# Four-layer hybrid trunk with streamed weights split into high and low parts

A Trainium2 kernel in Tile, and a series of changes to it. Each change is traced through the code, then its result is given.

The kernel runs four layers (A, B, C, A) over 256 tokens and streams its weight units, 1024 values per partition, into four "wr" slots, all but the first through `load_units`. The scalar engine rounds each unit to a float32r high part (`hi_of`) and the vector engine forms the remainder (`lo_of`), after which TensorE accumulates the split products in PSUM. Generators started by `spawn` write their next piece of work at later calls of `tick`, so the Python code itself fixes the written order, and a closing loop adds "program order" edges. In the last layer the column blocks in `SEVEN` use seven products in place of eight. Some of their weight operands are sums, which `sums_of_quarters` computes during earlier layers through the single "xs" slot and stores in the DRAM tiles `sums`.

## The inputs

The reference program's inputs, by name, type and shape:

~~~text
x: float32 [1, 256, 1024]
norm_gain: float32 [4, 1024]
a_w_in: float32 [2, 1024, 6144]
a_v_gain: float32 [2, 2048]
a_w_s: float32 [2, 8, 128, 128]
a_b_s: float32 [2, 8, 128]
a_w_out: float32 [2, 2048, 1024]
b_w_in: float32 [1, 1024, 10240]
b_q_gain: float32 [1, 3, 128]
b_k_gain: float32 [1, 3, 128]
b_w_out: float32 [1, 1024, 1024]
c_w_in: float32 [1, 1024, 4096]
c_w_grp: float32 [1, 4, 512, 512]
c_scale: float32 [1, 2048]
c_w_out: float32 [1, 2048, 1024]
~~~

## The kernel

This version passes the check below. Parts that the changes do not touch are left out, as marked.

~~~python
import math
import numpy as np
import concourse.bass as bass
import concourse.tile as tile
from concourse import mybir
from concourse._compat import with_exitstack
from concourse.masks import make_identity
F32 = mybir.dt.float32
F32R = mybir.dt.float32r
BF16 = mybir.dt.bfloat16
AF = mybir.ActivationFunctionType
ALU = mybir.AluOpType
PSUM = bass.MemoryType.PSUM
P = 128
D = 1024
S = 256
KT = D // P
HALF = 512
DEPTH = 4
EPS = 1e-6
HD = 128
NHEAD = 8
NG = 3
DILATIONS = (1, 4, 16)
SPAN = 128
ROPE = 32
POOLS = (2, 4, 8, 16)
C_ORDER = (3, 2, 1, 0)
PAD = 16
SCALE = 1.0 / math.sqrt(HD)
NEG = -1.0e30
UNIT = 1024
RAW_BUFS = 4
W_BUFS = 7
AHEAD = 5
TAIL = 4
MIX_LAG = 4
LAST_LAG = 1
LAST_AHEAD = 3
WARM = 13
SEVEN = (1, 3)
FIRST_PARTS = 5
@with_exitstack
def hybrid_trunk_kernel(ctx, tc, x, wts, norm_gainT, a_v_gain, a_wsT, a_bsT, b_gl, b_gv, c_scaleT,
                        masks, rope, rcnt, out):
    nc = tc.nc
    n_units = wts.shape[0]
    cp = ctx.enter_context(tc.tile_pool(name="cp", bufs=1))
    wp = ctx.enter_context(tc.tile_pool(name="wp", bufs=1))
    ps = ctx.enter_context(tc.tile_pool(name="ps", bufs=1, space=PSUM))
    dp = ctx.enter_context(tc.tile_pool(name="dp", bufs=1, space=bass.MemoryType.DRAM))
    def pp(name):
        return ps.tile([P, HALF], F32, tag="pp", name=name, bufs=4)
    def trp(name):
        return ps.tile([P, HALF], F32, tag="tr", name=name, bufs=1)
    def atp(name):
        return ps.tile([P, HALF], F32, tag="at", name=name, bufs=3)
    def tiny(n, name, tag="t"):
        return cp.tile([P, n], F32, tag=f"{tag}{n}", name=name, bufs=8)
    def pair(pool, shape, tag, name, bufs):
        return (pool.tile(shape, F32R, tag=tag + "h", name=name + "h", bufs=bufs),
                pool.tile(shape, F32R, tag=tag + "l", name=name + "l", bufs=bufs))
# ... lines 63 to 66 left out
    def hi_of(hi, src):
        nc.scalar.activation(hi, src, AF.Copy)
    def lo_of(lo, src, hi):
        nc.vector.tensor_tensor(lo, src, hi.bitcast(F32), op=ALU.subtract)
    tasks = []
    now = [0]
    rms_due = [None]
    def spawn(gen, delay=0):
        if delay == 0:
            try:
                delay = next(gen)
            except StopIteration:
                return
        tasks.append([now[0] + delay, gen])
    def tick():
        now[0] += 1
        if rms_due[0] and rms_due[0][0] <= now[0]:
            rms_due[0][1]()
            rms_due[0] = None
        for e in list(tasks):
            if e[0] <= now[0]:
# ... lines 88 to 91 left out
    done = set()
    def need(key):
        n = 0
        while key not in done:
            tick()
            n += 1
            assert n < 1000, (key, sorted(map(str, done)), [(e[1].__name__, e[1].gi_frame.f_lineno) for e in tasks])
    raws = []
    units = []
    used = [0]
    loaded = [0]
    split = [0]
    seq = list(range(n_units))
    sums = {(n, j): dp.tile([4, P, UNIT], F32, name=f"sums{n}{j}") for n in SEVEN for j in range(2)}
    def seven_units(n):
        return n_units - 48 + 8 * n
    for n in reversed(SEVEN):
        z = seven_units(n)
        seq[z:z + 8] = [e[j] for e in (((n, 0, 0), (n, 0, 1)), (z, z + 1), (z + 6, z + 7), ((n, 3, 0), (n, 3, 1)),
                                       (z + 2, z + 3), ((n, 2, 0), (n, 2, 1)), ((n, 1, 0), (n, 1, 1)))
                        for j in range(2)]
    n_seq = len(seq)
    def load_units(n):
        while loaded[0] < min(n, n_seq):
            i = loaded[0]
            raw = wp.tile([P, 2, HALF], F32, tag="wr", name=f"wr{i}", bufs=RAW_BUFS)
            src = sums[seq[i][0], seq[i][2]][seq[i][1]] if isinstance(seq[i], tuple) else wts[seq[i]]
            nc.sync.dma_start(raw, src.rearrange("p (k n) -> p k n", n=HALF))
            raws.append(raw)
            loaded[0] += 1
    def sums_of_quarters(parts):
        for n, j, c in parts:
            z = seven_units(n) + j
            cs = slice(c * 256, (c + 1) * 256)
            q = cp.tile([P, 4, 256], F32, tag="xs", name=f"qs{n}{j}{c}", bufs=1)
            nc.sync.dma_start(q, wts[z:z + 8:2][:, :, cs].rearrange("i p c -> p i c"))
            yield 6
            for a, b in ((0, 2), (2, 3), (3, 0), (1, 3)):
                nc.vector.tensor_tensor(q[:, a], q[:, a], q[:, b], op=ALU.add)
            yield 3
            nc.sync.dma_start(sums[n, j][:, :, cs].rearrange("i p c -> p i c"), q)
            yield 4
    lowered = [0]
    def split_hi(n):
        while split[0] < min(n, n_seq):
            u = split[0]
            load_units(u + 1)
            hi, lo = pair(wp, [P, 2, HALF], "w", f"w{u}", W_BUFS)
            hi_of(hi, raws[u])
            units.append((hi, lo))
            split[0] += 1
    def split_units(n):
        split_hi(n)
        while lowered[0] < min(n, n_seq):
            u = lowered[0]
            lo_of(units[u][1], raws[u], units[u][0])
            lowered[0] += 1
            load_units(u + 1 + RAW_BUFS)
    def next_unit():
        u = used[0]
        used[0] += 1
        split_units(u + 1)
        return units[u]
    def step(i, ahead=AHEAD, due=True):
        if due:
            tick()
        if i % 2 == 0:
            split_hi(used[0] + ahead)
        else:
            split_units(used[0] + ahead)
    xx = cp.tile([P, 2, D], F32, tag="x", name="x")
    xt = [xx[:, t] for t in range(2)]
    ident = cp.tile([P, P], F32, tag="ident", name="ident")
    m05_row = cp.tile([P, 32], F32, tag="m05", name="m05")
    junk = cp.tile([P, HALF + 32], BF16, tag="junk", name="junk")[:, :HALF]
    hT = cp.tile([P, 2 * KT * S + 16], F32R, tag="hT", name="hT")
    gT = cp.tile([P, DEPTH, KT], F32, tag="gT", name="gT")
    kc_first = cp.tile([P, 3 * D], F32, tag="kc", name="kc0")
    def load_x(k0, k1):
        nc.sync.dma_start(xx[:, :, k0 * P:k1 * P], x.rearrange("(t p) c -> p t c", p=P)[:, :, k0 * P:k1 * P])
    raws.append(wp.tile([P, 2, HALF], F32, tag="wr", name="wr0", bufs=RAW_BUFS))
    loaded[0] += 1
    first_unit = wts[0].rearrange("p (k n) -> p k n", n=HALF)
    nc.scalar.dma_start(raws[0][:, 0], first_unit[:, 0])
    nc.scalar.dma_start(gT, norm_gainT)
    load_x(0, 2)
    nc.sync.dma_start(raws[0][:, 1], first_unit[:, 1])
    load_x(2, 4)
    load_units(2)
    load_x(4, 8)
    load_units(RAW_BUFS)
    nc.sync.dma_start(kc_first[:, :HALF], a_v_gain[0:1, :HALF].partition_broadcast(P))
    make_identity(nc, ident)
    m05 = m05_row[:, :4]
    nc.gpsimd.memset(m05_row[:, :8], -0.5)
    r_rows = [m05_row[:, 8 * t + 8:8 * t + 9] for t in range(2)]
    def late(layer):
        return layer == 0
    r_tok = [None, None]
    def h_parts(layer):
        o = 16 if layer in (0, DEPTH - 1) else 0
        return [hT[:, o + i * KT * S:o + (i + 1) * KT * S].rearrange("p (k s) -> p k s", s=S) for i in range(2)]
    hcur = [None, None]
    warm = atp("warm")
    for _ in range(WARM):
        nc.tensor.transpose(warm[:, :P], ident, ident)
    nc.scalar.activation(junk[:, :4], m05, AF.Square)
    def half_ss(t, n, ss):
        nc.scalar.activation(junk, xt[t][:, n * HALF:(n + 1) * HALF], AF.Square, scale=1.0 / 32.0,
                             accum_out=ss[:, n:n + 1])
    def norm_rms(layer, t, ss):
        ms = tiny(1, f"ms{layer}{t}")
        nc.vector.scalar_tensor_tensor(ms, ss[:, 0:1], EPS, ss[:, 1:2], op0=ALU.add, op1=ALU.add)
        r = r_rows[t] if late(layer) else tiny(1, f"r{layer}{t}")
        r_tok[t] = r
        nc.gpsimd.tensor_tensor(r, ms, m05[:, 0:1], op=ALU.pow)
        return r
    def norm_scale(layer, t, r):
        if late(layer):
            return xt[t].rearrange("p (n c) -> p n c", c=HALF)
        xs = cp.tile([P, 2, HALF], F32, tag="xs", name=f"xs{layer}{t}", bufs=1)
        for n in range(2):
            nc.vector.tensor_scalar(xs[:, n], xt[t][:, n * HALF:(n + 1) * HALF], r[:, 0:1], None, op0=ALU.mult)
        return xs
    def h_turn(layer, t, n, xs, bank):
        pt = bank(f"hp{layer}{t}{n}").rearrange("p (k c) -> p k c", c=P)
        for k in range(4):
            nc.tensor.transpose(pt[:, k], xs[:, n, k * P:(k + 1) * P], ident)
        return pt
    def h_high(layer, t, k, pt):
        nc.scalar.activation(h_parts(layer)[0][:, k, t * P:(t + 1) * P], pt[:, k % 4], AF.Copy,
                             scale=gT[:, layer, k:k + 1])
    def h_low(layer, t, k, pt):
        hTh, hTl = (a[:, k, t * P:(t + 1) * P] for a in h_parts(layer))
        nc.vector.scalar_tensor_tensor(hTl, pt[:, k % 4], gT[:, layer, k:k + 1], hTh.bitcast(F32), op0=ALU.mult,
                                       op1=ALU.subtract)
    def norm_transpose(layer, t, xs):
        pts = [h_turn(layer, t, n, xs, trp if n else atp) for n in range(2)]
        for k in range(KT):
            h_high(layer, t, k, pts[k // 4])
# ... lines 232 to 235 left out
    def norm_task(layer, t, ss):
        r = norm_rms(layer, t, ss[t])
        yield 1
        xs = norm_scale(layer, t, r)
        yield 3 - t
        for i in norm_transpose(layer, t, xs):
            if t == 0 and i == KT + 1:
                yield 1
            if t == 0 and i == KT + 3:
                spawn(norm_task(layer, 1, ss))
        done.add(("h", layer, t))
    def h_t(k, t):
        sl = slice(t * P, (t + 1) * P)
        return hcur[0][:, k, sl], hcur[1][:, k, sl]
    def h_all(k):
        return hcur[0][:, k, :], hcur[1][:, k, :]
    def proj_tok(name, skew=None):
        o = [pp(f"{name}_{t}") for t in range(2)]
        if skew is not None:
            ws = [next_unit() for j in range(4)]
            for t in range(2):
                need(("h", skew, t))
                for k in range(KT):
                    w = ws[k // 2]
                    mm3(o[t], h_t(k, t), (w[0][:, k % 2], w[1][:, k % 2]), k == 0, k == KT - 1)
                    if k % 2:
                        tick()
                        if t == 1:
                            split_units(used[0] + min(k // 2 + 1, W_BUFS - 4))
            return o
        for j in range(4):
            w = next_unit()
            for kk in range(2):
                k = 2 * j + kk
                for t in range(2):
                    mm3(o[t], h_t(k, t), (w[0][:, kk], w[1][:, kk]), k == 0, k == KT - 1)
                step(kk)
        return o
    def proj_first(name):
# ... lines 275 to 277 left out
        def turn(u):
            pts[u] = (trp if u == 3 else atp)(f"hp0{u}").rearrange("p (k t c) -> p k t c", t=2, c=P)
            for t in range(2):
                for k in range(2):
                    nc.tensor.transpose(pts[u][:, k, t], xt[t][:, (2 * u + k) * P:(2 * u + k + 1) * P], ident)
        def part(k):
            return pts[k // 2][:, k % 2].rearrange("p t c -> p (t c)"), gT[:, 0, k:k + 1]
        def high(k):
            pt, g = part(k)
            nc.scalar.activation(hh[:, k], pt, AF.Copy, scale=g)
        def low(k):
            pt, g = part(k)
            nc.vector.scalar_tensor_tensor(hl[:, k], pt, g, hh[:, k].bitcast(F32), op0=ALU.mult, op1=ALU.subtract)
        def w_pair(u):
            units.append(pair(wp, [P, 2, HALF], "w", f"w{u}", W_BUFS))
            split[0] += 1
        def w_high(u, kk):
            hi_of(units[u][0][:, kk], raws[u][:, kk])
        def w_low(u, kk):
            lo_of(units[u][1][:, kk], raws[u][:, kk], units[u][0][:, kk])
            if kk:
                lowered[0] += 1
                load_units(u + 1 + RAW_BUFS)
        def products(k):
            wh, wl = (a[:, k % 2] for a in units[k // 2])
            for t in range(2):
                for i, h in enumerate(h_t(k, t)):
                    nc.tensor.matmul(o[t], h, wh, start=k == 0 and i == 0, stop=False, skip_group_check=True)
            for t in range(2):
                nc.tensor.matmul(o[t], h_t(k, t)[0], wl, start=False, stop=k == KT - 1, skip_group_check=True)
        turn(0)
        turn(1)
        w_pair(0)
        high(0)
        high(1)
# ... lines 313 to 359 left out
    def proj_feat(name):
        o = [pp(f"{name}_{i}") for i in range(2)]
        for j in range(4):
            w = next_unit()
            for kk in range(2):
                k = 2 * j + kk
                for c in range(4):
                    sl = slice(c * P, (c + 1) * P)
                    mm3(o[c // 2][:, (c % 2) * S:(c % 2 + 1) * S], (w[0][:, kk, sl], w[1][:, kk, sl]),
                        h_all(k), k == 0 and c % 2 == 0, k == KT - 1)
                step(kk)
        return o
    def proj_out(layer, nkt, yT):
        acc = [[pp(f"wo{layer}_{t}{n}") for n in range(2)] for t in range(2)]
        jt = (nkt - TAIL) // 2
        for j in range(jt):
            for n in range(2):
                w = next_unit()
                for kk in range(2):
                    k = 2 * j + kk
                    for t in range(2):
                        mm3(acc[t][n], yT(k, t), (w[0][:, kk], w[1][:, kk]), k == 0, False)
                    step(kk, AHEAD if nkt == 16 else LAST_AHEAD)
        tail = [(j, n, next_unit()) for j in range(jt, nkt // 2) for n in range(2)]
        if nkt == 16:
            tail.sort(key=lambda e: e[1])
        ss = [tiny(2, f"ss{layer}_{t}") for t in range(2)]
        for t in range(2):
            for i, (j, n, w) in enumerate(tail):
                for kk in range(2):
                    k = 2 * j + kk
                    mm3(acc[t][n], yT(k, t), (w[0][:, kk], w[1][:, kk]), False, k == nkt - 1)
                if t == 0 and nkt == 16 and i == 0:
                    split_units(used[0] + 3)
                if t == 0 and nkt != 16 and i == 2:
                    split_units(used[0] + 1)
                    split_hi(used[0] + 3)
                if t == 1 and i == 0:
                    split_units(used[0] + 4)
                if j == nkt // 2 - 1:
# ... lines 400 to 403 left out
                    elif t == 0:
                        half_ss(t, n, ss[t])
                if layer < DEPTH - 1 and i == 3:
                    if t == 0:
                        split_units(used[0] + 2)
                        spawn(norm_task(layer + 1, 0, ss))
                        split_units(used[0] + 3)
                    else:
                        for n in range(2):
                            half_ss(1, n, ss[1])
                tick()
    def load_a(layer, j):
        kc = kc_first if layer == 0 else cp.tile([P, 3 * D], F32, tag="kc", name=f"kc{layer}")
        wsT = kc[:, 2 * D:].rearrange("p (g c) -> p g c", c=P)
        n0 = HALF if layer == 0 else 0
        nc.gpsimd.dma_start(kc[:, n0:2 * D], a_v_gain[j:j + 1, n0:].partition_broadcast(P))
        nc.gpsimd.dma_start(wsT, a_wsT[j])
        bsT = cp.tile([P, 24], F32, tag="bs", name=f"bs{layer}")[:, :8]
        nc.gpsimd.dma_start(bsT, a_bsT[:, j])
        for g in range(8):
            nc.gpsimd.affine_select(out=wsT[:, g], in_=wsT[:, g], pattern=[[1, P]], compare_op=ALU.is_ge,
                                    fill=0.0, base=0, channel_multiplier=-1)
        return kc, wsT, bsT
    def layer_a(layer, consts, pl, mid):
        hcur[:] = h_parts(layer)
        first = proj_first(f"v{layer}0") if layer == 0 else None
        kc, wsT, bsT = consts()
        def tmp(tag, name, bufs):
            return pl.tile([P, HALF], F32, tag=tag, name=name, bufs=bufs)
        vs = [tiny(8, f"vs{layer}{t}")[:, :4] for t in range(2)]
        v = []
        wsr = []
        def v_task(n, o):
            vh, vl = pair(pl, [P, 2, HALF], "v", f"v{layer}{n}", 5)
            v.append((vh, vl))
            vv = [tmp("vv", f"vv{layer}{n}{t}", 2) for t in range(2)]
            for t in range(2):
                nc.scalar.activation(junk, o[t], AF.Square, scale=r_tok[t][:, 0:1] if late(layer) else 1.0,
                                     accum_out=vs[t][:, n:n + 1])
                nc.vector.tensor_tensor(vv[t], o[t], kc[:, n * HALF:(n + 1) * HALF], op=ALU.mult)
            yield 1
            for t in range(2):
                hi_of(vh[:, t], vv[t])
            yield 1
            for t in range(2):
                lo_of(vl[:, t], vv[t], vh[:, t])
            done.add(("v", layer, n))
            if n < 3:
                return
            yield 1
            rs = []
            for t in range(2):
                ms = tiny(1, f"vms{layer}{t}")
                nc.vector.tensor_reduce(ms, vs[t], axis=mybir.AxisListType.X, op=ALU.add)
                me = tiny(1, f"vme{layer}{t}")
                nc.vector.tensor_scalar(me, ms, 1.0 / 2048.0, EPS, op0=ALU.mult, op1=ALU.add)
                r = tiny(1, f"vr{layer}{t}")
                nc.gpsimd.tensor_tensor(r, me, m05[:, 0:1], op=ALU.pow)
                if late(layer):
                    rr = tiny(1, f"vrr{layer}{t}")
                    nc.gpsimd.tensor_tensor(rr, r, r_tok[t], op=ALU.mult)
                    r = rr
                rs.append(r)
            for t in range(2):
                yield 1
                wh, wl = pair(pl, [P, 8, P], "wsr", f"wsr{layer}{t}", 2)
                nc.scalar.activation(wh, wsT, AF.Copy, scale=rs[t][:, 0:1])
                yield 1
                nc.vector.scalar_tensor_tensor(wl, wsT, rs[t][:, 0:1], wh.bitcast(F32), op0=ALU.mult,
                                               op1=ALU.subtract)
                wsr.append((wh, wl))
            done.add(("wsr", layer))
            mid()
        yT = []
        mxs = {}
        def mix_task(n):
            while ("wsr", layer) not in done or ("v", layer, n) not in done:
                yield 1
            mxs[n] = []
            for t in range(2):
                mx = atp(f"mx{layer}{n}{t}")
                for gg in range(2):
                    g = 2 * n + gg
                    sl = slice(gg * 256, (gg + 1) * 256)
                    mm3(mx[:, sl], (wsr[t][0][:, g], wsr[t][1][:, g]),
                        (v[n][0][:, t, sl], v[n][1][:, t, sl]), True, True)
                mxs[n].append(mx)
            done.add(("mx", layer, n))
        def y_task(n, up, us):
            while ("mx", layer, n) not in done:
                yield 1
            yh, yl = pair(pl, [P, 4, S], "v", f"y{layer}{n}", 5)
            yT.append((yh, yl))
            ys = []
            for t in range(2):
                y = tmp("yy", f"yy{layer}{n}{t}", 2)
                if late(layer):
                    nc.vector.scalar_tensor_tensor(us[t], up[t], r_tok[t][:, 0:1], us[t], op0=ALU.mult, op1=ALU.mult)
                else:
                    nc.vector.tensor_tensor(us[t], up[t], us[t], op=ALU.mult)
                for gg in range(2):
                    sl = slice(gg * 256, (gg + 1) * 256)
                    nc.vector.scalar_tensor_tensor(y[:, sl], mxs[n][t][:, sl], bsT[:, 2 * n + gg:2 * n + gg + 1],
                                                   us[t][:, sl], op0=ALU.add, op1=ALU.mult)
                ys.append(y)
            yield 2
            for t in range(2):
                sl = slice(t * P, (t + 1) * P)
                pt = trp(f"yp{layer}{n}{t}").rearrange("p (k c) -> p k c", c=P)
                for k in range(4):
                    nc.tensor.transpose(pt[:, k], ys[t][:, k * P:(k + 1) * P], ident)
                hi_of(yh[:, :, sl], pt)
                yield 1
                lo_of(yl[:, :, sl], pt, yh[:, :, sl])
                if t == 0:
                    yield 1
            done.add(("y", layer, n))
        if layer == DEPTH - 1:
            smh, sml = pair(pl, [P, 4, 4, P], "sm", f"sm{layer}", 1)
        def sums_task():
            q = {}
            for k, t in ((1, 1), (0, 1), (0, 0), (1, 0)):
                d = q[k, t] = tmp("sz", f"sq{layer}{k}{t}", 4).rearrange("p (k c) -> p k c", c=P)
                hh, hl = (a[:, 4 * k:4 * k + 4, t * P:(t + 1) * P].bitcast(F32) for a in hcur)
                nc.vector.tensor_tensor(d, hh, hl, op=ALU.add)
                yield 1
            a11, a12, a21, a22 = q[0, 0], q[1, 0], q[0, 1], q[1, 1]
            for i, (d, a, b, op) in enumerate(((a22, a21, a22, ALU.subtract), (a21, a11, a21, ALU.subtract),
                                               (a11, a22, a11, ALU.subtract), (a12, a12, a11, ALU.add))):
                nc.vector.tensor_tensor(d, a, b, op=op)
                hi_of(smh[:, i], d)
                yield 1
                lo_of(sml[:, i], d, smh[:, i])
                yield 1
            done.add(("sums", layer))
        S_A21_A22, S_A11_A21, S_REST, S_A12_REST = range(4)
        def seven_products(n):
            need(("sums", layer))
            def sm(i):
                return lambda k: (smh[:, i, k], sml[:, i, k])
            def product(o, a, first):
                for j in range(2):
                    w = next_unit()
                    for kk in range(2):
                        k = 2 * j + kk
                        mm3(o, a(k), (w[0][:, kk], w[1][:, kk]), first and k == 0, k == 3)
                        step(kk, due=kk == 1)
            def minus(o, name):
                d = tmp("vv", name, 2)
                nc.scalar.activation(d, o, AF.Copy, scale=-1.0)
                return d
            def keep(o, name):
                d = tmp("sz", name, 4)
                nc.scalar.activation(d, o, AF.Copy)
                return d
            r = {}
            def keep_task(key, how, o):
                r[key] = how(o, f"{key}{layer}{n}")
                yield 1
            zb = pp(f"zb{layer}{n}")
            product(zb, sm(S_A21_A22), True)
            spawn(keep_task("q5", keep, zb), 1)
            xb = pp(f"xb{layer}{n}")
            product(xb, lambda k: h_t(k, 0), True)
            spawn(keep_task("p1", keep, xb), 1)
            product(zb, sm(S_A12_REST), False)
            product(xb, sm(S_REST), False)
            spawn(keep_task("n2", minus, xb), 1)
            yb = pp(f"yb{layer}{n}")
            product(yb, lambda k: h_t(4 + k, 0), True)
            z0, u0 = r["p1"], r["n2"]
            def first_task():
                nc.vector.tensor_tensor(z0, yb, z0, op=ALU.add)
                nc.scalar.activation(z0, z0, AF.Silu)
                yield 1
                nc.vector.tensor_tensor(u0, zb, u0, op=ALU.add)
            spawn(first_task(), 1)
            spawn(mix_task(n), 2)
            product(xb, sm(S_A11_A21), False)
            spawn(keep_task("n3", minus, xb), 1)
            wb = pp(f"wb{layer}{n}")
            product(wb, lambda k: h_t(4 + k, 1), True)
            z1, u1 = r["n3"], r["q5"]
            def second_task():
                nc.vector.tensor_tensor(u1, u1, z1, op=ALU.add)
                nc.vector.tensor_tensor(z1, wb, z1, op=ALU.subtract)
                nc.scalar.activation(z1, z1, AF.Silu)
                yield 1
            spawn(second_task(), 1)
            spawn(y_task(n, (u0, u1), (z0, z1)), 2)
        for n in range(4):
            spawn(v_task(n, first if first and n == 0 else
                         proj_tok(f"v{layer}{n}", skew=layer if n == 0 else None)))
            if layer == DEPTH - 1 and n == 0:
                spawn(sums_task(), 4)
        if layer == 0:
            spawn(sums_of_quarters(parts[:FIRST_PARTS]))
        for n in range(4):
            if layer == DEPTH - 1 and n in SEVEN:
                seven_products(n)
                continue
            zp = proj_tok(f"z{layer}{n}")
            us = []
            for t in range(2):
                sz = tmp("sz", f"sz{layer}{n}{t}", 4)
                nc.scalar.activation(sz, zp[t], AF.Silu, scale=r_tok[t][:, 0:1] if late(layer) else 1.0)
                us.append(sz)
            spawn(mix_task(n), 4)
            spawn(y_task(n, proj_tok(f"u{layer}{n}"), us))
        def get(k, t):
            need(("y", layer, k // 4))
            sl = slice(t * P, (t + 1) * P)
            return yT[k // 4][0][:, k % 4, sl], yT[k // 4][1][:, k % 4, sl]
        proj_out(layer, 16, get)
    def load_b():
        kc = cp.tile([P, 3 * D], F32, tag="kc", name="kcb")
# ... lines 620 to 626 left out
        gv = cp.tile([P, 2 * NG], F32, tag="gv", name="gv")
# ... lines 628 to 637 left out
    def layer_b(layer, consts, pl):
# ... lines 639 to 644 left out
        def qk_task(hp, g, o):
# ... lines 646 to 649 left out
            qn = [pl.tile([P, 4, HD], F32, tag="qn", name=f"qn{hp}{g}{t}", bufs=2) for t in range(2)]
            ov = [o[t].rearrange("p (h d) -> p h d", d=HD) for t in range(2)]
            def square(t):
                for h in range(4):
                    nc.scalar.activation(junk[:, :HD], ov[t][:, h], AF.Square, accum_out=ssq[t][:, h:h + 1])
# ... lines 655 to 658 left out
            def scale(t):
                for h in range(4):
                    nc.scalar.activation(qn[t][:, h], ov[t][:, h], AF.Copy, scale=rq[t][:, h:h + 1])
            def rotate(t):
                ra = pl.tile([P, 4, ROPE], F32, tag="ra", name=f"ra{hp}{g}{t}", bufs=1)
                rb = pl.tile([P, 4, ROPE], F32, tag="rb", name=f"rb{hp}{g}{t}", bufs=1)
# ... lines 665 to 672 left out
                nc.vector.tensor_tensor(qn[t][:, :, :ROPE], ra, rb, op=ALU.add)
            pts = [None, None]
            def transpose(t):
                pts[t] = trp(f"qt{hp}{g}{t}").rearrange("p (h c) -> p h c", c=P)
# ... lines 677 to 681 left out
            def low(t):
                for a in range(2):
                    d = (slice(None), slice(2 * a, 2 * a + 2), slice(t * P, (t + 1) * P))
                    nc.vector.scalar_tensor_tensor(ql[d], pts[t][:, 2 * a:2 * a + 2], gv[:, 2 * g + a:2 * g + a + 1],
                                                   qh[d].bitcast(F32), op0=ALU.mult, op1=ALU.subtract)
# ... lines 687 to 689 left out
            yield 3
            assert rms_due[0] is None
            scale(0)
            yield 1
# ... lines 694 to 708 left out
        def score_task(hp, h):
            p0 = pl.tile([P, NG, P], F32, tag="p0", name=f"p0{hp}{h}", bufs=2)
            p1 = pl.tile([P, NG, S], F32, tag="p1", name=f"p1{hp}{h}", bufs=2)
# ... lines 712 to 736 left out
            nc.vector.tensor_tensor_reduce(f1[:, 2 * S:], s1[1][:, :S], m1[:, 2 * S:], 1.0, mx[1][:, 0:1],
                                           op0=ALU.add, op1=ALU.max, accum_out=mx[2])
            nc.vector.tensor_scalar(nb[1], mx[2], -SCALE, None, op0=ALU.mult)
            nc.scalar.activation(f1, f1, AF.Exp, bias=nb[1][:, 0:1], scale=SCALE, accum_out=l[1])
            yield 2
# ... lines 742 to 748 left out
        def mix_task(hp, vals, szT):
# ... lines 750 to 773 left out
            def low(ci):
                pt, th, tl, c, off = pts[ci]
                lo_of(tl[:, :c], pt[:, :c], th[:, :c])
            def product(ci):
                pt, th, tl, c, off = pts[ci]
                for (h, g, kt), c0 in zip(chunks[ci], off):
                    w = S if kt == 0 else P
                    mm3(o[:, (h + 1) * S - w:(h + 1) * S], val(g, kt, h), (th[:, c0:c0 + w], tl[:, c0:c0 + w]),
                        g == 0 and kt == 0, (h, g, kt) in ends)
            yh, yl = pair(pl, [P, 2, S], "yb", f"yb{hp}", 4)
            yT.append((yh, yl))
            def gated(h):
# ... lines 786 to 789 left out
                lo_of(yl[:, h], szT[:, sl], yh[:, h])
            nch = len(chunks)
            for i in range(nch + 2):
                if i >= 2:
                    while ("v", hp) not in done or ("v2", hp) not in done:
                        yield 1
                    product(i - 2)
                if i < nch:
                    while any(("p", hp, h) not in done for h, _, _ in chunks[i]):
                        yield 1
                    transpose(i)
# ... lines 801 to 817 left out
            yield 1
            lo_of(v2l.rearrange(fl), vp, v2h.rearrange(fl))
            done.add(("v2", hp))
        def gate(b):
            zp = proj_feat(f"bz{b}")
            for i in range(2):
                nc.scalar.activation(szT[:, 2 * b + i], zp[i], AF.Silu)
        szT = pl.tile([P, 4, HALF], F32, name="szT")
        for hp in range(NHEAD // 2):
            for g in range(NG):
                spawn(qk_task(hp, g, proj_tok(f"qk{hp}{g}", skew=layer if hp == 0 and g == 0 else None)))
                if hp == 0 and g == 0:
                    spawn(sums_of_quarters(parts[FIRST_PARTS:]))
                    gate(0)
                    gate(1)
            o = proj_tok(f"v01{hp}")
            vh, vl = pair(pl, [P, 2, HALF], "v01", f"v01{hp}", 1)
            spawn(val_task(hp, o, vh, vl))
            vp = pp(f"v2p{hp}")
            for j in range(2):
                w = [a.rearrange("p a b -> p (a b)") for a in next_unit()]
                for kk in range(4):
                    k = 4 * j + kk
                    ws = [a[:, kk * 256:(kk + 1) * 256] for a in w]
                    for t in range(2):
                        mm3(vp[:, t * 256:(t + 1) * 256], h_t(k, t), ws, k == 0 and t == 0, k == KT - 1)
                    if kk % 2:
                        step(kk // 2)
            v2h, v2l = pair(pl, [P, 2, 256], "v2", f"v2{hp}", 1)
            spawn(val2_task(hp, vp, v2h, v2l))
            spawn(mix_task(hp, (vh, vl, v2h, v2l), szT[:, hp]), LAST_LAG if hp == NHEAD // 2 - 1 else MIX_LAG)
        def get(k, t):
            need(("yb", k // 2))
# ... lines 851 to 853 left out
    def layer_c(layer, pl):
        hcur[:] = h_parts(layer)
        csc = pl.tile([P, 32], F32, name="csc")[:, :16]
        nc.gpsimd.dma_start(csc, c_scaleT)
        rcn = pl.tile([P, 4, PAD], F32, name="rcn")
        nc.gpsimd.dma_start(rcn, rcnt)
        def tmp(tag, name, bufs):
            return pl.tile([P, HALF], F32, tag=tag, name=name, bufs=bufs)
        def padded(tag, name, bufs):
            return pl.tile([P, 2, PAD + S], F32, tag=tag, name=name, bufs=bufs)
# ... lines 864 to 866 left out
        def gate_tok(g, zp):
            szs[g] = [tmp("sz", f"szT{g}{i}", 6) for i in range(2)]
            sz = [tmp("czs", f"czs{g}{t}", 2) for t in range(2)]
            for t in range(2):
                nc.scalar.activation(sz[t], zp[t], AF.Silu)
            yield 2
            for i in range(2):
                st = atp(f"czt{g}{i}")
                for t in range(2):
                    for k in range(2):
                        c0 = k * S + t * P
                        nc.tensor.transpose(st[:, c0:c0 + P], sz[t][:, (2 * i + k) * P:(2 * i + k + 1) * P], ident)
                nc.scalar.activation(szs[g][i], st, AF.Copy)
                yield 1
            done.add(("sz", g))
        def gate_feat(g, zp):
            szs[g] = [tmp("sz", f"szT{g}{i}", 6) for i in range(2)]
            for i in range(2):
                nc.scalar.activation(szs[g][i], zp[i], AF.Silu)
            done.add(("sz", g))
            yield 1
        def pool_task(g, xp):
            w = POOLS[g]
            dh, dl = pair(pl, [P, 4, S], "cd", f"cd{g}", 2)
            dT[g] = (dh, dl)
            xc = [padded("xc", f"xc{g}{i}", 4) for i in range(2)]
            for i in range(2):
                nc.gpsimd.memset(xc[i][:, :, :PAD], 0.0)
                nc.scalar.activation(xc[i][:, :, PAD:], xp[i].rearrange("p (a s) -> p a s", s=S), AF.Copy)
            yield 1
            for i in range(2):
                cur, lag = xc[i], 1
                while lag < w:
                    nx = padded("nx", f"nx{g}{i}{lag}", 3)
                    lo = 2 * lag - 1
                    nc.vector.tensor_tensor(nx[:, :, lo:], cur[:, :, lo:], cur[:, :, lo - lag:PAD + S - lag],
                                            op=ALU.add)
                    cur, lag = nx, 2 * lag
                    yield 1
                d = pl.tile([P, 2, S], F32, tag="cdd", name=f"cdd{g}{i}", bufs=2)
                nc.vector.scalar_tensor_tensor(d, cur[:, :, PAD:], 1.0 / w, xc[i][:, :, PAD:], op0=ALU.mult,
                                               op1=ALU.subtract)
                e = pl.tile([P, 2, PAD], F32, tag="ce", name=f"ce{g}{i}", bufs=2)[:, :, :w - 1]
                nc.vector.tensor_tensor(e, cur[:, :, PAD:PAD + w - 1],
                                        rcn[:, g:g + 1, :w - 1].to_broadcast([P, 2, w - 1]), op=ALU.mult)
                nc.vector.tensor_tensor(d[:, :, :w - 1], e, xc[i][:, :, PAD:PAD + w - 1], op=ALU.subtract)
                hi_of(dh[:, 2 * i:2 * i + 2], d)
                yield 1
                lo_of(dl[:, 2 * i:2 * i + 2], d, dh[:, 2 * i:2 * i + 2])
            done.add(("d", g))
        def group(g):
            need(("d", g))
            o = [pp(f"cg{g}{i}") for i in range(2)]
            dh, dl = dT[g]
            for j in range(2):
                w = next_unit()
                for kk in range(2):
                    k = 2 * j + kk
                    for c in range(4):
                        sl = slice(c * P, (c + 1) * P)
                        mm3(o[c // 2][:, (c % 2) * S:(c % 2 + 1) * S], (w[0][:, kk, sl], w[1][:, kk, sl]),
                            (dh[:, k], dl[:, k]), k == 0 and c % 2 == 0, k == 3)
                    step(kk)
            need(("sz", g))
            spawn(group_task(g, o))
        def group_task(g, o):
# ... lines 933 to 935 left out
            for i in range(2):
                y = pl.tile([P, 2, S], F32, tag="cyy", name=f"cyy{g}{i}", bufs=2)
                for a in range(2):
                    c = 4 * g + 2 * i + a
                    nc.vector.scalar_tensor_tensor(y[:, a], o[i][:, a * S:(a + 1) * S], csc[:, c:c + 1],
                                                   szs[g][i][:, a * S:(a + 1) * S], op0=ALU.mult, op1=ALU.mult)
                ys.append(y)
            yield 1
            for i in range(2):
                hi_of(yh[:, 2 * i:2 * i + 2], ys[i])
            yield 1
            for i in range(2):
                lo_of(yl[:, 2 * i:2 * i + 2], ys[i], yh[:, 2 * i:2 * i + 2])
            done.add(("cy", g))
        a, b, c, d = C_ORDER
        spawn(gate_tok(a, proj_tok(f"cz{a}", skew=layer)))
        spawn(gate_feat(b, proj_feat(f"cz{b}")))
        spawn(pool_task(a, proj_feat(f"cx{a}")))
        spawn(pool_task(b, proj_feat(f"cx{b}")))
        spawn(pool_task(c, proj_feat(f"cx{c}")))
        group(a)
        spawn(gate_feat(c, proj_feat(f"cz{c}")))
        group(b)
        spawn(pool_task(d, proj_feat(f"cx{d}")))
        group(c)
        spawn(gate_feat(d, proj_feat(f"cz{d}")))
        group(d)
        def get(k, t):
            need(("cy", C_ORDER[k // 4]))
            yh, yl = yT[C_ORDER[k // 4]]
            sl = slice(t * P, (t + 1) * P)
            return yh[:, k % 4, sl], yl[:, k % 4, sl]
        proj_out(layer, 16, get)
    box = {}
    parts = [(n, j, c) for n in SEVEN for j in range(2) for c in range(4)]
    def after_ws():
        spawn(load_b())
    with tc.tile_pool(name="L0", bufs=1, reuse_waits="tile") as pl:
        layer_a(0, lambda: load_a(0, 0), pl, after_ws)
    with tc.tile_pool(name="L1", bufs=1, reuse_waits="tile") as pl:
        layer_b(1, box["b"], pl)
    with tc.tile_pool(name="L2", bufs=1, reuse_waits="tile") as pl:
        consts = load_a(3, 1)
        layer_c(2, pl)
    with tc.tile_pool(name="L3", bufs=1, reuse_waits="tile") as pl:
        layer_a(3, lambda: consts, pl, lambda: None)
    last = {}
    keep = mybir.DependencyInfo(mybir.DependencyClass.NoSync, mybir.DependencyReason.DATA)
    for i in list(nc.cur_bb.bb.instructions):
# ... lines 985 to 987 left out
        if e in last:
            tc.add_manual_dep(i, last[e].name, keep, reason="program order")
        last[e] = i
def _units(w):
    k = w.shape[0] // 256
    return w.reshape(k, 2, P, HALF).transpose(0, 2, 1, 3).reshape(k, P, UNIT)
def _out_units(w):
    k = w.shape[0] // 256
    a = w.reshape(k, 2, P, 2, HALF).transpose(0, 3, 2, 1, 4)
    return a.reshape(2 * k, P, UNIT)
def _weight_stream(a_w_in, a_w_out, b_w_in, b_w_out, c_w_in, c_w_grp, c_w_out):
    parts = []
    def layer_a(j):
        w = a_w_in[j]
        for n in range(4):
            parts.append(_units(w[:, 2048 + n * HALF:2048 + (n + 1) * HALF]))
        for n in range(4):
            parts.append(_units(w[:, 4096 + n * HALF:4096 + (n + 1) * HALF]))
            parts.append(_units(w[:, n * HALF:(n + 1) * HALF]))
        parts.append(_out_units(a_w_out[j]))
    layer_a(0)
    w = b_w_in[0]
    for hp in range(4):
        def cols(kind, g):
            c = kind * 3072 + g * 1024 + hp * 256
            return w[:, c:c + 256]
        for g in range(3):
            parts.append(_units(np.concatenate([cols(0, g), cols(1, g)], axis=1)))
            if hp == 0 and g == 0:
                parts.append(_units(w[:, 9216:9728]))
                parts.append(_units(w[:, 9728:10240]))
        parts.append(_units(np.concatenate([cols(2, 0), cols(2, 1)], axis=1)))
        parts.append(cols(2, 2).reshape(2, 4, P, 256).transpose(0, 2, 1, 3).reshape(2, P, UNIT))
    parts.append(_out_units(b_w_out[0]))
    w = c_w_in[0]
    def xc(g):
        parts.append(_units(w[:, g * HALF:(g + 1) * HALF]))
    def zc(g):
        parts.append(_units(w[:, 2048 + g * HALF:2048 + (g + 1) * HALF]))
    def gr(g):
        parts.append(_units(c_w_grp[0, g]))
    a, b, c, d = C_ORDER
    for f, g in ((zc, a), (zc, b), (xc, a), (xc, b), (xc, c), (gr, a), (zc, c), (gr, b), (xc, d), (gr, c),
                 (zc, d), (gr, d)):
        f(g)
    parts.append(_out_units(np.concatenate([c_w_out[0, g * HALF:(g + 1) * HALF] for g in C_ORDER], axis=0)))
    layer_a(1)
    return np.concatenate(parts, axis=0)
def _masks():
    q = np.arange(S)[:, None]
    k = np.arange(S)[None, :]
    ms = []
    for dil in DILATIONS:
# ... lines 1041 to 1045 left out
def _rope():
    inv = np.power(500000.0, -np.arange(16) / 16.0).astype(np.float32)
    ang = (np.arange(S, dtype=np.float32)[:, None] * inv[None, :]).astype(np.float64)
    c, s = np.cos(ang).astype(np.float32), np.sin(ang).astype(np.float32)
    tab = np.stack([np.concatenate([c, c], 1), np.concatenate([-s, s], 1)])
    return np.ascontiguousarray(tab.reshape(2, 2, P, ROPE).transpose(2, 0, 1, 3))
def _rcnt():
    r = np.stack([1.0 / np.minimum(np.arange(PAD) + 1, w) for w in POOLS]).astype(np.float32)
    return np.ascontiguousarray(np.broadcast_to(r[None], (P, 4, PAD)))
_OUTS = [((S, D), 'float32')]
def kernel(**inputs):
# ... lines 1057 to 1080 left out
    for name, a in host.items():
        a = np.ascontiguousarray(a)
        arrays[f"in_{name}_dram"] = a
        args.append(nc.dram_tensor(f"in_{name}_dram", a.shape, mybir.dt.from_np(a.dtype), kind="ExternalInput").ap())
    for n, (shape, dtype) in enumerate(_OUTS):
        dt = mybir.dt.from_np(np.dtype(dtype))
        args.append(nc.dram_tensor(f"out_{n}_dram", shape, dt, kind="ExternalOutput").ap())
# ... lines 1088 to 1092 left out
~~~

## The check

Each version is built for the chip and then run in the instruction-level simulator with its race detector on. The run must end, and the outputs must be finite and agree with the reference within bounds. A version can fail by a data race (a PSUM bank conflict among them), a semaphore race, a deadlock, NaN or inf, wrong values, a read of memory that it has not written, or a refusal by the build. The simulator fills memory that was never written with NaN and refuses most reads of bytes that still belong to an earlier tile. Tile gives a tile its slot at its first write; tiles of one tag take their slots in the order in which the code first writes them, while other ready work may be reordered; a deadlock over slots is found when the kernel is built.

## Change 1, to the kernel above

~~~diff
--- before.py
+++ after.py
@@ -39,7 +39,7 @@
 LAST_AHEAD = 3
 WARM = 13
 SEVEN = (1, 3)
-FIRST_PARTS = 5
+PARTS = (4, 8)
 @with_exitstack
 def hybrid_trunk_kernel(ctx, tc, x, wts, norm_gainT, a_v_gain, a_wsT, a_bsT, b_gl, b_gv, c_scaleT,
                         masks, rope, rcnt, out):
@@ -101,6 +101,7 @@
     used = [0]
     loaded = [0]
     split = [0]
+    lowered = [0]
     seq = list(range(n_units))
     sums = {(n, j): dp.tile([4, P, UNIT], F32, name=f"sums{n}{j}") for n in SEVEN for j in range(2)}
     def seven_units(n):
@@ -111,10 +112,20 @@
                                        (z + 2, z + 3), ((n, 2, 0), (n, 2, 1)), ((n, 1, 0), (n, 1, 1)))
                         for j in range(2)]
     n_seq = len(seq)
+    raw_users = {"wr": [-1] * RAW_BUFS, "xs": [-1], "wx": [-1]}
+    last_pool = [None]
+    def raw_place(i):
+        return ("wr", "wr", "wr", "wr", "xs", "wx")[i % 6] if i >= n_units - 48 else "wr"
+    def load_free():
+        while loaded[0] < n_seq and raw_users[raw_place(loaded[0])][0] < lowered[0]:
+            load_units(loaded[0] + 1)
     def load_units(n):
         while loaded[0] < min(n, n_seq):
             i = loaded[0]
-            raw = wp.tile([P, 2, HALF], F32, tag="wr", name=f"wr{i}", bufs=RAW_BUFS)
+            tag = raw_place(i)
+            pool = {"wr": wp, "xs": cp, "wx": last_pool[0]}[tag]
+            raw = pool.tile([P, 2, HALF], F32, tag=tag, name=f"wr{i}", bufs=len(raw_users[tag]))
+            raw_users[tag] = raw_users[tag][1:] + [i]
             src = sums[seq[i][0], seq[i][2]][seq[i][1]] if isinstance(seq[i], tuple) else wts[seq[i]]
             nc.sync.dma_start(raw, src.rearrange("p (k n) -> p k n", n=HALF))
             raws.append(raw)
@@ -125,13 +136,13 @@
             cs = slice(c * 256, (c + 1) * 256)
             q = cp.tile([P, 4, 256], F32, tag="xs", name=f"qs{n}{j}{c}", bufs=1)
             nc.sync.dma_start(q, wts[z:z + 8:2][:, :, cs].rearrange("i p c -> p i c"))
-            yield 6
+            yield 8
             for a, b in ((0, 2), (2, 3), (3, 0), (1, 3)):
                 nc.vector.tensor_tensor(q[:, a], q[:, a], q[:, b], op=ALU.add)
-            yield 3
+                yield 1
+            yield 2
             nc.sync.dma_start(sums[n, j][:, :, cs].rearrange("i p c -> p i c"), q)
-            yield 4
-    lowered = [0]
+            yield 6
     def split_hi(n):
         while split[0] < min(n, n_seq):
             u = split[0]
@@ -146,7 +157,7 @@
             u = lowered[0]
             lo_of(units[u][1], raws[u], units[u][0])
             lowered[0] += 1
-            load_units(u + 1 + RAW_BUFS)
+            load_free()
     def next_unit():
         u = used[0]
         used[0] += 1
@@ -170,6 +181,7 @@
     def load_x(k0, k1):
         nc.sync.dma_start(xx[:, :, k0 * P:k1 * P], x.rearrange("(t p) c -> p t c", p=P)[:, :, k0 * P:k1 * P])
     raws.append(wp.tile([P, 2, HALF], F32, tag="wr", name="wr0", bufs=RAW_BUFS))
+    raw_users["wr"] = raw_users["wr"][1:] + [0]
     loaded[0] += 1
     first_unit = wts[0].rearrange("p (k n) -> p k n", n=HALF)
     nc.scalar.dma_start(raws[0][:, 0], first_unit[:, 0])
@@ -297,7 +309,7 @@
             lo_of(units[u][1][:, kk], raws[u][:, kk], units[u][0][:, kk])
             if kk:
                 lowered[0] += 1
-                load_units(u + 1 + RAW_BUFS)
+                load_free()
         def products(k):
             wh, wl = (a[:, k % 2] for a in units[k // 2])
             for t in range(2):
@@ -426,6 +438,7 @@
         return kc, wsT, bsT
     def layer_a(layer, consts, pl, mid):
         hcur[:] = h_parts(layer)
+        last_pool[0] = pl
         first = proj_first(f"v{layer}0") if layer == 0 else None
         kc, wsT, bsT = consts()
         def tmp(tag, name, bufs):
@@ -489,7 +502,7 @@
                         (v[n][0][:, t, sl], v[n][1][:, t, sl]), True, True)
                 mxs[n].append(mx)
             done.add(("mx", layer, n))
-        def y_task(n, up, us):
+        def y_task(n, up, us, wait=2):
             while ("mx", layer, n) not in done:
                 yield 1
             yh, yl = pair(pl, [P, 4, S], "v", f"y{layer}{n}", 5)
@@ -506,7 +519,7 @@
                     nc.vector.scalar_tensor_tensor(y[:, sl], mxs[n][t][:, sl], bsT[:, 2 * n + gg:2 * n + gg + 1],
                                                    us[t][:, sl], op0=ALU.add, op1=ALU.mult)
                 ys.append(y)
-            yield 2
+            yield wait
             for t in range(2):
                 sl = slice(t * P, (t + 1) * P)
                 pt = trp(f"yp{layer}{n}{t}").rearrange("p (k c) -> p k c", c=P)
@@ -590,14 +603,14 @@
                 nc.scalar.activation(z1, z1, AF.Silu)
                 yield 1
             spawn(second_task(), 1)
-            spawn(y_task(n, (u0, u1), (z0, z1)), 2)
+            spawn(y_task(n, (u0, u1), (z0, z1), 5), 2)
         for n in range(4):
             spawn(v_task(n, first if first and n == 0 else
                          proj_tok(f"v{layer}{n}", skew=layer if n == 0 else None)))
             if layer == DEPTH - 1 and n == 0:
                 spawn(sums_task(), 4)
         if layer == 0:
-            spawn(sums_of_quarters(parts[:FIRST_PARTS]))
+            spawn(sums_of_quarters(parts[:PARTS[0]]))
         for n in range(4):
             if layer == DEPTH - 1 and n in SEVEN:
                 seven_products(n)
@@ -827,7 +840,7 @@
             for g in range(NG):
                 spawn(qk_task(hp, g, proj_tok(f"qk{hp}{g}", skew=layer if hp == 0 and g == 0 else None)))
                 if hp == 0 and g == 0:
-                    spawn(sums_of_quarters(parts[FIRST_PARTS:]))
+                    spawn(sums_of_quarters(parts[PARTS[0]:sum(PARTS)]))
                     gate(0)
                     gate(1)
             o = proj_tok(f"v01{hp}")
~~~

The change lets the last layer's weight loads also use the "xs" and "wx" slots through raw_place and load_free, slows sums_of_quarters, and divides its parts by PARTS. Two things are to be checked: whether load_free requests a slot only after its previous user's lo_of has been written, and whether every slice of sums that load_units reads has been stored by a spawned sums_of_quarters.

`load_units` now ends each request with `raw_users[tag] = raw_users[tag][1:] + [i]`, and unit 0 is recorded beside `wr0`. The first entry is thus the unit that the next request displaces. `load_free` wants it below `lowered[0]`, which rises only after a `lo_of`. The slower parts also clear "xs" in time: one part spans 20 ticks, so the last stores come 74 ticks after the spawn in layer 0 and 154 in layer_b, while `norm_scale` follows no earlier than ticks 92 and 164. Slots are requested in a safe order.

`parts` has 2 * 2 * 4 = 16 entries. The two spawns that covered all of them now take `parts[:4]` and `parts[4:12]`, so (3, 1, 0) to (3, 1, 3) lose their store and `sums[3, 1]` stays unwritten in every column. `seq` still holds (3, 0, 1), (3, 3, 1), (3, 2, 1) and (3, 1, 1), and `load_units` reads a full slice of `sums[3, 1]` for each. The simulator filled that tile with NaN, so the first such load reads NaN.

Verdict: it produces NaN or inf.

Result: the version produced NaN or inf.

~~~text
NonfiniteError: sums31_69 has 131072 nan elements, 100%
~~~

## Change 2, to the kernel above

~~~diff
--- before.py
+++ after.py
@@ -39,7 +39,7 @@
 LAST_AHEAD = 3
 WARM = 13
 SEVEN = (1, 3)
-FIRST_PARTS = 5
+PARTS = (4, 8)
 @with_exitstack
 def hybrid_trunk_kernel(ctx, tc, x, wts, norm_gainT, a_v_gain, a_wsT, a_bsT, b_gl, b_gv, c_scaleT,
                         masks, rope, rcnt, out):
@@ -101,6 +101,7 @@
     used = [0]
     loaded = [0]
     split = [0]
+    lowered = [0]
     seq = list(range(n_units))
     sums = {(n, j): dp.tile([4, P, UNIT], F32, name=f"sums{n}{j}") for n in SEVEN for j in range(2)}
     def seven_units(n):
@@ -111,6 +112,13 @@
                                        (z + 2, z + 3), ((n, 2, 0), (n, 2, 1)), ((n, 1, 0), (n, 1, 1)))
                         for j in range(2)]
     n_seq = len(seq)
+    raw_users = {"wr": [-1] * RAW_BUFS, "xs": [-1], "wx": [-1]}
+    last_pool = [None]
+    def raw_place(i):
+        return ("wr", "wr", "wr", "wr", "xs", "wx")[i % 6] if i >= n_units - 48 else "wr"
+    def load_free():
+        while loaded[0] < n_seq and raw_users[raw_place(loaded[0])][0] < lowered[0]:
+            load_units(loaded[0] + 1)
     def load_units(n):
         while loaded[0] < min(n, n_seq):
             i = loaded[0]
@@ -146,7 +154,7 @@
             u = lowered[0]
             lo_of(units[u][1], raws[u], units[u][0])
             lowered[0] += 1
-            load_units(u + 1 + RAW_BUFS)
+            load_free()
     def next_unit():
         u = used[0]
         used[0] += 1
@@ -170,6 +178,7 @@
     def load_x(k0, k1):
         nc.sync.dma_start(xx[:, :, k0 * P:k1 * P], x.rearrange("(t p) c -> p t c", p=P)[:, :, k0 * P:k1 * P])
     raws.append(wp.tile([P, 2, HALF], F32, tag="wr", name="wr0", bufs=RAW_BUFS))
+    raw_users["wr"] = raw_users["wr"][1:] + [0]
     loaded[0] += 1
     first_unit = wts[0].rearrange("p (k n) -> p k n", n=HALF)
     nc.scalar.dma_start(raws[0][:, 0], first_unit[:, 0])
@@ -297,7 +306,7 @@
             lo_of(units[u][1][:, kk], raws[u][:, kk], units[u][0][:, kk])
             if kk:
                 lowered[0] += 1
-                load_units(u + 1 + RAW_BUFS)
+                load_free()
         def products(k):
             wh, wl = (a[:, k % 2] for a in units[k // 2])
             for t in range(2):
@@ -426,6 +435,7 @@
         return kc, wsT, bsT
     def layer_a(layer, consts, pl, mid):
         hcur[:] = h_parts(layer)
+        last_pool[0] = pl
         first = proj_first(f"v{layer}0") if layer == 0 else None
         kc, wsT, bsT = consts()
         def tmp(tag, name, bufs):
@@ -489,7 +499,7 @@
                         (v[n][0][:, t, sl], v[n][1][:, t, sl]), True, True)
                 mxs[n].append(mx)
             done.add(("mx", layer, n))
-        def y_task(n, up, us):
+        def y_task(n, up, us, wait=2):
             while ("mx", layer, n) not in done:
                 yield 1
             yh, yl = pair(pl, [P, 4, S], "v", f"y{layer}{n}", 5)
@@ -506,7 +516,7 @@
                     nc.vector.scalar_tensor_tensor(y[:, sl], mxs[n][t][:, sl], bsT[:, 2 * n + gg:2 * n + gg + 1],
                                                    us[t][:, sl], op0=ALU.add, op1=ALU.mult)
                 ys.append(y)
-            yield 2
+            yield wait
             for t in range(2):
                 sl = slice(t * P, (t + 1) * P)
                 pt = trp(f"yp{layer}{n}{t}").rearrange("p (k c) -> p k c", c=P)
@@ -590,14 +600,14 @@
                 nc.scalar.activation(z1, z1, AF.Silu)
                 yield 1
             spawn(second_task(), 1)
-            spawn(y_task(n, (u0, u1), (z0, z1)), 2)
+            spawn(y_task(n, (u0, u1), (z0, z1), 5), 2)
         for n in range(4):
             spawn(v_task(n, first if first and n == 0 else
                          proj_tok(f"v{layer}{n}", skew=layer if n == 0 else None)))
             if layer == DEPTH - 1 and n == 0:
                 spawn(sums_task(), 4)
         if layer == 0:
-            spawn(sums_of_quarters(parts[:FIRST_PARTS]))
+            spawn(sums_of_quarters(parts[:PARTS[0]]))
         for n in range(4):
             if layer == DEPTH - 1 and n in SEVEN:
                 seven_products(n)
@@ -827,7 +837,7 @@
             for g in range(NG):
                 spawn(qk_task(hp, g, proj_tok(f"qk{hp}{g}", skew=layer if hp == 0 and g == 0 else None)))
                 if hp == 0 and g == 0:
-                    spawn(sums_of_quarters(parts[FIRST_PARTS:]))
+                    spawn(sums_of_quarters(parts[PARTS[0]:sum(PARTS)]))
                     gate(0)
                     gate(1)
             o = proj_tok(f"v01{hp}")
@@ -949,6 +959,7 @@
             done.add(("cy", g))
         a, b, c, d = C_ORDER
         spawn(gate_tok(a, proj_tok(f"cz{a}", skew=layer)))
+        spawn(sums_of_quarters(parts[sum(PARTS):]))
         spawn(gate_feat(b, proj_feat(f"cz{b}")))
         spawn(pool_task(a, proj_feat(f"cx{a}")))
         spawn(pool_task(b, proj_feat(f"cx{b}")))
~~~

The change replaces the fixed load-ahead with load_free, which consults raw_users, and spreads the sums_of_quarters parts over three layers while load_units keeps its body. Two things are to be checked: whether load_units reads each slice of sums only after the store that fills it, and whether the raw_users entries that load_free tests follow the tiles really held in the "wr" slots.

The stores into `sums` come from `sums_of_quarters`, first spawned after layer 0's four v projections. The reads come from `load_units`, whenever `load_free` allows. `load_units` never updates `raw_users`, so `raw_users["wr"]` stays `[-1, -1, -1, 0]` and the other lists stay `[-1]`. Since -1 is always below `lowered[0]`, the first `load_free` writes the loads of all remaining units, 16 slices of `sums` among them, ahead of every store. That would be a read of unwritten memory in the run, but the build stops first.

The load of `q` is on `nc.sync`, and the "program order" edges put it behind all those loads. Its adds are written six ticks after the spawn, in the third z unit. The next vector work is `lo_of` for the unit five ahead, the last u unit of n = 0. That `lo_of` waits for the adds, the adds for `q`, and `q` for the load four units further on. This load waits for one of four "wr" slots, the oldest held until that `lo_of`. The circle is closed, and the last `wl` read of `kc` is stuck behind the adds too.

Verdict: it deadlocks.

Result: the version deadlocked.

~~~text
DeadlockException: Deadlock detected!
Tile kcb_1158 (needed by I-1159, InstDMACopy from kernel.py::632) is waiting for a slot of tag 'kc' of pool 'cp' (bufs=1); all of that tag's slots are held by kc0_76.
Tile wr27_182 (needed by I-183, InstDMACopy from kernel.py::127) is waiting for a slot of tag 'wr' of pool 'wp' (bufs=4); all of that tag's slots are held by wr23_174, wr24_176, wr25_178, wr26_180.
If the tiles on a line above must be live at the same time, raise bufs= for their tag or give some of them another tag.
  line 1099, in kernel: with _tile.TileContext(nc) as tc:
~~~

## Change 3, to the kernel above

~~~diff
--- before.py
+++ after.py
@@ -39,7 +39,7 @@
 LAST_AHEAD = 3
 WARM = 13
 SEVEN = (1, 3)
-FIRST_PARTS = 5
+PARTS = (4, 8)
 @with_exitstack
 def hybrid_trunk_kernel(ctx, tc, x, wts, norm_gainT, a_v_gain, a_wsT, a_bsT, b_gl, b_gv, c_scaleT,
                         masks, rope, rcnt, out):
@@ -101,6 +101,7 @@
     used = [0]
     loaded = [0]
     split = [0]
+    lowered = [0]
     seq = list(range(n_units))
     sums = {(n, j): dp.tile([4, P, UNIT], F32, name=f"sums{n}{j}") for n in SEVEN for j in range(2)}
     def seven_units(n):
@@ -111,10 +112,20 @@
                                        (z + 2, z + 3), ((n, 2, 0), (n, 2, 1)), ((n, 1, 0), (n, 1, 1)))
                         for j in range(2)]
     n_seq = len(seq)
+    raw_users = {"wr": [-1] * RAW_BUFS, "xs": [-1], "wx": [-1]}
+    last_pool = [None]
+    def raw_place(i):
+        return ("wr", "wr", "wr", "wr", "xs", "wx")[i % 6] if i >= n_units - 48 else "wr"
+    def load_free():
+        while loaded[0] < n_seq and raw_users[raw_place(loaded[0])][0] < lowered[0]:
+            load_units(loaded[0] + 1)
     def load_units(n):
         while loaded[0] < min(n, n_seq):
             i = loaded[0]
-            raw = wp.tile([P, 2, HALF], F32, tag="wr", name=f"wr{i}", bufs=RAW_BUFS)
+            tag = raw_place(i)
+            pool = {"wr": wp, "xs": cp, "wx": last_pool[0]}[tag]
+            raw = pool.tile([P, 2, HALF], F32, tag=tag, name=f"wr{i}", bufs=len(raw_users[tag]))
+            raw_users[tag] = raw_users[tag][1:] + [i]
             src = sums[seq[i][0], seq[i][2]][seq[i][1]] if isinstance(seq[i], tuple) else wts[seq[i]]
             nc.sync.dma_start(raw, src.rearrange("p (k n) -> p k n", n=HALF))
             raws.append(raw)
@@ -125,13 +136,13 @@
             cs = slice(c * 256, (c + 1) * 256)
             q = cp.tile([P, 4, 256], F32, tag="xs", name=f"qs{n}{j}{c}", bufs=1)
             nc.sync.dma_start(q, wts[z:z + 8:2][:, :, cs].rearrange("i p c -> p i c"))
-            yield 6
+            yield 7
             for a, b in ((0, 2), (2, 3), (3, 0), (1, 3)):
                 nc.vector.tensor_tensor(q[:, a], q[:, a], q[:, b], op=ALU.add)
-            yield 3
+                yield 1
+            yield 2
             nc.sync.dma_start(sums[n, j][:, :, cs].rearrange("i p c -> p i c"), q)
             yield 4
-    lowered = [0]
     def split_hi(n):
         while split[0] < min(n, n_seq):
             u = split[0]
@@ -146,7 +157,7 @@
             u = lowered[0]
             lo_of(units[u][1], raws[u], units[u][0])
             lowered[0] += 1
-            load_units(u + 1 + RAW_BUFS)
+            load_free()
     def next_unit():
         u = used[0]
         used[0] += 1
@@ -170,6 +181,7 @@
     def load_x(k0, k1):
         nc.sync.dma_start(xx[:, :, k0 * P:k1 * P], x.rearrange("(t p) c -> p t c", p=P)[:, :, k0 * P:k1 * P])
     raws.append(wp.tile([P, 2, HALF], F32, tag="wr", name="wr0", bufs=RAW_BUFS))
+    raw_users["wr"] = raw_users["wr"][1:] + [0]
     loaded[0] += 1
     first_unit = wts[0].rearrange("p (k n) -> p k n", n=HALF)
     nc.scalar.dma_start(raws[0][:, 0], first_unit[:, 0])
@@ -297,7 +309,7 @@
             lo_of(units[u][1][:, kk], raws[u][:, kk], units[u][0][:, kk])
             if kk:
                 lowered[0] += 1
-                load_units(u + 1 + RAW_BUFS)
+                load_free()
         def products(k):
             wh, wl = (a[:, k % 2] for a in units[k // 2])
             for t in range(2):
@@ -426,6 +438,7 @@
         return kc, wsT, bsT
     def layer_a(layer, consts, pl, mid):
         hcur[:] = h_parts(layer)
+        last_pool[0] = pl
         first = proj_first(f"v{layer}0") if layer == 0 else None
         kc, wsT, bsT = consts()
         def tmp(tag, name, bufs):
@@ -489,7 +502,7 @@
                         (v[n][0][:, t, sl], v[n][1][:, t, sl]), True, True)
                 mxs[n].append(mx)
             done.add(("mx", layer, n))
-        def y_task(n, up, us):
+        def y_task(n, up, us, wait=2):
             while ("mx", layer, n) not in done:
                 yield 1
             yh, yl = pair(pl, [P, 4, S], "v", f"y{layer}{n}", 5)
@@ -506,7 +519,7 @@
                     nc.vector.scalar_tensor_tensor(y[:, sl], mxs[n][t][:, sl], bsT[:, 2 * n + gg:2 * n + gg + 1],
                                                    us[t][:, sl], op0=ALU.add, op1=ALU.mult)
                 ys.append(y)
-            yield 2
+            yield wait
             for t in range(2):
                 sl = slice(t * P, (t + 1) * P)
                 pt = trp(f"yp{layer}{n}{t}").rearrange("p (k c) -> p k c", c=P)
@@ -590,14 +603,14 @@
                 nc.scalar.activation(z1, z1, AF.Silu)
                 yield 1
             spawn(second_task(), 1)
-            spawn(y_task(n, (u0, u1), (z0, z1)), 2)
+            spawn(y_task(n, (u0, u1), (z0, z1), 5), 2)
         for n in range(4):
             spawn(v_task(n, first if first and n == 0 else
                          proj_tok(f"v{layer}{n}", skew=layer if n == 0 else None)))
             if layer == DEPTH - 1 and n == 0:
                 spawn(sums_task(), 4)
         if layer == 0:
-            spawn(sums_of_quarters(parts[:FIRST_PARTS]))
+            spawn(sums_of_quarters(parts[:PARTS[0]]))
         for n in range(4):
             if layer == DEPTH - 1 and n in SEVEN:
                 seven_products(n)
@@ -827,7 +840,7 @@
             for g in range(NG):
                 spawn(qk_task(hp, g, proj_tok(f"qk{hp}{g}", skew=layer if hp == 0 and g == 0 else None)))
                 if hp == 0 and g == 0:
-                    spawn(sums_of_quarters(parts[FIRST_PARTS:]))
+                    spawn(sums_of_quarters(parts[PARTS[0]:sum(PARTS)]))
                     gate(0)
                     gate(1)
             o = proj_tok(f"v01{hp}")
@@ -949,6 +962,7 @@
             done.add(("cy", g))
         a, b, c, d = C_ORDER
         spawn(gate_tok(a, proj_tok(f"cz{a}", skew=layer)))
+        spawn(sums_of_quarters(parts[sum(PARTS):]))
         spawn(gate_feat(b, proj_feat(f"cz{b}")))
         spawn(pool_task(a, proj_feat(f"cx{a}")))
         spawn(pool_task(b, proj_feat(f"cx{b}")))
~~~

The change places some last-layer raw units in "xs" and "wx" slots, drives loads by load_free, and spreads sums_of_quarters over three layers with new delays. Two things are to be checked: whether the single "xs" slot passes between q, norm_scale and raw units only after each holder's last access is written, and whether last_pool[0] is the open L3 pool at every "wx" load.

One part loads `q` at tick 0, adds at 7 to 10, stores at 13 and ends at 17. Four parts in layer 0 store their last at tick 64 after the spawn; `norm_scale` follows no earlier than 64 + 24 + 4 = 92. Eight parts in layer_b store their last at 132 against 164, and the last four in layer_c at 64 against 100. Each new share is spawned after a `proj_tok` that did `need(("h", skew, t))`, or in layer 0 where `norm_scale` makes no tile, so earlier reads of "xs" are written. The first raw unit there waits behind two "wr" units that need `lowered[0]` at `n_units - 50`, well past the skewed projection. Later ones wait on `raw_users["xs"]`. The slot passes on safely.

"wx" is chosen only for `i >= n_units - 48`, and the same two "wr" units stand before the first. Layer 2 ends with `lowered[0]` at `n_units - 60`. `last_pool[0] = pl` runs at the top of `layer_a(3)`, before the ten further `lo_of` that the first "wx" load waits for, so every "wx" tile comes from the open L3 pool.

Verdict: it passes the check.

Result: the version passed the check.

## Change 4, on top of change 3

~~~diff
--- before.py
+++ after.py
@@ -142,7 +142,7 @@
                 yield 1
             yield 2
             nc.sync.dma_start(sums[n, j][:, :, cs].rearrange("i p c -> p i c"), q)
-            yield 4
+            yield 6
     def split_hi(n):
         while split[0] < min(n, n_seq):
             u = split[0]
@@ -962,11 +962,11 @@
             done.add(("cy", g))
         a, b, c, d = C_ORDER
         spawn(gate_tok(a, proj_tok(f"cz{a}", skew=layer)))
-        spawn(sums_of_quarters(parts[sum(PARTS):]))
         spawn(gate_feat(b, proj_feat(f"cz{b}")))
         spawn(pool_task(a, proj_feat(f"cx{a}")))
         spawn(pool_task(b, proj_feat(f"cx{b}")))
         spawn(pool_task(c, proj_feat(f"cx{c}")))
+        spawn(sums_of_quarters(parts[sum(PARTS):]))
         group(a)
         spawn(gate_feat(c, proj_feat(f"cz{c}")))
         group(b)
~~~

The change lengthens the pause after each sums_of_quarters store and spawns the layer_c share later, just before group(a). Two things are to be checked: whether the final q in the "xs" slot has its adds and store written before norm_scale for the last layer first writes its xs tile, and whether all stores to sums precede the loads that read them.

A part now spans 19 ticks, so the four start at ticks 0, 19, 38 and 57 after the spawn. The last `q` is added at 64 to 67 and stored at 70. After the spawn come four `group` calls of 4 ticks, three projections of 8, 24 ticks of stepped units in `proj_out` and 3 of its tail. No `need` adds ticks: `pool_task(a)`, the longest, takes 11 ticks and has 16. `norm_task(3, 0)` starts next, and `norm_scale` writes at tick 68, two ticks before the store.

In between, `t == 1 and i == 0` writes `lo_of` for the last layer's fourth unit on vector, behind `norm_scale`, and then the eighth unit's load on `nc.sync`, ahead of the store. With the "program order" edges, `norm_scale` waits for the one "xs" slot, `q` for its store, and the store for that load. The load waits for a "wr" slot, all four held by the fourth to seventh units, and the fourth's `lo_of` waits for `norm_scale`. Nothing can move. The loads of `sums[3, 1]` are written far later, so the second place holds.

Verdict: it deadlocks.

Result: the version deadlocked.

~~~text
DeadlockException: Deadlock detected!
Tile wr215_6882 (needed by I-6883, InstDMACopy from kernel.py::130) is waiting for a slot of tag 'wr' of pool 'wp' (bufs=4); all of that tag's slots are held by wr211_6799, wr212_6818, wr213_6835, wr214_6838.
Tile xs30_6869 (needed by I-6870, InstTensorScalarPtr from kernel.py::226) is waiting for a slot of tag 'xs' of pool 'cp' (bufs=1); all of that tag's slots are held by qs313_6751.
If the tiles on a line above must be live at the same time, raise bufs= for their tag or give some of them another tag.
  line 1102, in kernel: with _tile.TileContext(nc) as tc:
~~~

## Change 5, on top of change 3

~~~diff
--- before.py
+++ after.py
@@ -519,7 +519,7 @@
                     nc.vector.scalar_tensor_tensor(y[:, sl], mxs[n][t][:, sl], bsT[:, 2 * n + gg:2 * n + gg + 1],
                                                    us[t][:, sl], op0=ALU.add, op1=ALU.mult)
                 ys.append(y)
-            yield wait
+            yield 2
             for t in range(2):
                 sl = slice(t * P, (t + 1) * P)
                 pt = trp(f"yp{layer}{n}{t}").rearrange("p (k c) -> p k c", c=P)
~~~

The change makes y_task always pause two ticks before its transposes, leaving its wait argument unread. Two things are to be checked: whether the earlier trp requests after seven_products leave the one "tr" bank with a previous user whose reads are already written, and whether the transposes still follow the writes of ys, including those that depend on first_task and second_task.

Count ticks from the start of `seven_products(1)`. `y_task(0)` is spawned just before, with its mix already done, so it requests `trp` at ticks 2 and 4 and writes the matching `lo_of` at 3 and 5. The seven products take 14 ticks, and `y_task(1)` is spawned with delay 2, so it starts at 16. With a pause of two it requests `trp` at 18 and 20, and writes the last `lo_of` at 21. `y_task(2)` requests its first at 32 and ends at 35; `y_task(3)` requests its first at 48. Each request finds the last `hi_of` and `lo_of` on the "tr" bank written, and within one task the `yield 1` pair separates the two tiles.

`first_task` runs at ticks 11 and 12. `second_task` is spawned at 14 with delay 1, and writes `u1`, `z1` and the Silu together at 15. `y_task(1)` writes both `ys` tiles at 16, before its `yield 2`, and the transposes name those tiles at 18 and 20. Tile makes TensorE wait for the vector writes, so the order of data is kept.

Verdict: it passes the check.

Result: the version passed the check.

## Change 6, on top of change 3

~~~diff
--- before.py
+++ after.py
@@ -181,7 +181,6 @@
     def load_x(k0, k1):
         nc.sync.dma_start(xx[:, :, k0 * P:k1 * P], x.rearrange("(t p) c -> p t c", p=P)[:, :, k0 * P:k1 * P])
     raws.append(wp.tile([P, 2, HALF], F32, tag="wr", name="wr0", bufs=RAW_BUFS))
-    raw_users["wr"] = raw_users["wr"][1:] + [0]
     loaded[0] += 1
     first_unit = wts[0].rearrange("p (k n) -> p k n", n=HALF)
     nc.scalar.dma_start(raws[0][:, 0], first_unit[:, 0])
@@ -309,7 +308,7 @@
             lo_of(units[u][1][:, kk], raws[u][:, kk], units[u][0][:, kk])
             if kk:
                 lowered[0] += 1
-                load_free()
+                load_units(u + 1 + RAW_BUFS)
         def products(k):
             wh, wl = (a[:, k % 2] for a in units[k // 2])
             for t in range(2):
~~~

The change drops the raw_users record for unit 0 and has w_low call load_units(u + 1 + RAW_BUFS) instead of load_free. Two things are to be checked: whether raw_users["wr"] names the true holders of the four slots by the first load_free call, and whether each load requested in w_low takes a slot whose previous unit has had its last lo_of written.

`raw_users["wr"]` begins as four entries of -1. `load_units(2)` and `load_units(RAW_BUFS)` append 1, 2 and 3, which gives `[-1, 1, 2, 3]`: only unit 0 is missing, and a -1 stands in its place at the front. Requesting unit 4 shifts that entry out and leaves `[1, 2, 3, 4]`, the true holders, since unit 4 takes the slot of unit 0. Should `load_free` itself make that request, it runs only after `lowered[0]` has become at least 1, where -1 and 0 give the same answer. From then on the list is exact.

In `w_low`, the second half of unit u is written by `lo_of`, then `lowered[0]` is raised, and `load_units(u + 1 + RAW_BUFS)` stops at unit u + 4. "wr" tiles are first written in code order over four slots, so unit u + 4 takes the slot of unit u, whose counted `lo_of` has just been written. `load_free` with `lowered[0]` at u + 1 allows that same last unit. Each load therefore waits only for work already written ahead of it.

Verdict: it passes the check.

Result: the version passed the check.
